# A change to a kernel

A Trainium2 kernel in raw Bass. Each change is traced through the code before it is run; then its result is given, and at the end why.

## The inputs

From the reference program:

~~~python
D_MODEL = 1024
BATCH = 1
SEQ = 512
DEPTH = 1
CHUNK = 64
Q_BLOCK = 128
HEAD_DIM = 64
N_HEADS_SB = 8
N_HEADS_FOX = 8
D_SB = N_HEADS_SB * HEAD_DIM
D_FOX = N_HEADS_FOX * HEAD_DIM
N_BRANCH = 2
IN_SIZES = (D_SB, D_SB, D_SB, D_SB,
            D_FOX, D_FOX, D_FOX, D_FOX,
            N_HEADS_FOX,
            N_BRANCH * D_MODEL)
D_IN = sum(IN_SIZES)
EPS = 1e-6
NEG_BIG = -1e30
N_MEM = 256
MIX_WIDTH = D_MODEL
DA_WIDTH = MIX_WIDTH // 2
CV_WIDTH = MIX_WIDTH - DA_WIDTH
DA_HEADS = 4
DA_VDIM = DA_WIDTH // DA_HEADS
DA_QKDIM = DA_VDIM // 2
ROT_DIM = DA_QKDIM // 4
ROPE_THETA = 500000.0
CV_KERNEL = 31
X_HEADS = 4
X_HEAD_DIM = D_MODEL // X_HEADS
D_FF = 2816
FFN_KERNEL = 3
Q_COLS = DA_HEADS * 2 * DA_QKDIM
K_COLS = DA_HEADS * 2 * DA_QKDIM
V_COLS = DA_HEADS * DA_VDIM
CV_COLS = 2 * CV_WIDTH
IN_COLS = Q_COLS + K_COLS + V_COLS + CV_COLS
_drawn_inputs = setup_inputs
def setup_inputs(seed=0):
    out = dict(first_inputs(seed))
    for name, value in second_inputs(seed + 1).items():
        if name != "x":
            out[name + "_2"] = value
    return out
def setup_inputs(seed=0):
    import zlib
    import numpy as np
    out = dict(_drawn_inputs(seed))
    spreads = {}
    factors = {'norm_g': 5.564,
     'b_gate': 8.0,
     'norm_mix_g_2': 3.1,
     'lam_q1_2': 8.0,
     'lam_k1_2': 2.839,
     'subln_g_2': 5.929,
     'cv_dw_b_2': 3.525,
     'cv_ln_g_2': 6.006,
     'cv_ln_b_2': 6.723,
     'norm_cross_g_2': 8.0,
     'norm_mem_g_2': 8.0,
     'norm_ffn_g_2': 3.988,
     'norm_final_g_2': 2.855}
    for name, (base, spread) in spreads.items():
        noise = np.random.default_rng([zlib.crc32(name.encode()), seed]).standard_normal(out[name].shape)
        drawn = base * np.exp(spread * noise) if base else spread * noise
        out[name] = __import__('jax').numpy.asarray(drawn.astype(out[name].dtype))
    for name, factor in factors.items():
        out[name] = (out[name] * factor).astype(out[name].dtype)
    return out
~~~

## The kernel

This version passes the check below. Parts that the changes do not touch are left out, as marked.

~~~python
from contextlib import ExitStack
import numpy as np
import concourse.bass as bass
from concourse import mybir
F32 = mybir.dt.float32
F32R = mybir.dt.float32r
BF16 = mybir.dt.bfloat16
I32 = mybir.dt.int32
ALU = mybir.AluOpType
ACT = mybir.ActivationFunctionType
AX_X = mybir.AxisListType.X
P = 128
T = 512
# ... lines 14 to 31 left out
N_R = 6
NCON = len(CONSTS) * 128 + 16
def constants():
# ... lines 35 to 51 left out
    out = np.zeros((128, NCON), np.float32)
    for n, name in enumerate(CONSTS):
        o = n * 128 + (16 if n >= N_R else 0)
        out[:, o:o + 128] = c[name]
# ... lines 56 to 62 stand in the diff
        out[g + 8:g + 16, o + 8] = inv
    out[:, o + 9] = EPS
    return out
def masks():
# ... lines 67 to 71 left out
    def up(self, *key):
        self.n += self.step
        if self.counting:
            assert key not in self.value, (self.name, key)
            self.value[key] = self.n
        else:
            assert self.value[key] == self.n, (self.name, key)
        return self.sem, self.step
    def at(self, key):
        return self.value[key]
class Nothing:
    def then_inc(self, sem, n):
        return self
class Engine:
    def __init__(self, e=None):
        self.e, self.passed, self.none = e, {}, Nothing()
    def wait_ge(self, signal, *key):
        if self.e is None:
            return
        n = signal.at(key)
        if self.passed.get(signal.name, 0) < n:
            self.passed[signal.name] = n
            self.e.wait_ge(signal.sem, n)
    def mm(self, out, lhs, rhs, start, stop, skip=False):
        return self.none if self.e is None else self.e.matmul(out, lhs, rhs, start=start, stop=stop,
                                                              skip_group_check=skip)
    def turn(self, out, in_, ident):
        return self.none if self.e is None else self.e.transpose(out, in_, ident)
    def fn(self, out, in_, func, **kw):
        return self.none if self.e is None else self.e.activation(out, in_, func, **kw)
    def tt(self, out, a, b, op):
        return self.none if self.e is None else self.e.tensor_tensor(out, a, b, op)
# ... lines 104 to 109 left out
    def cp(self, out, in_):
        return self.none if self.e is None else self.e.tensor_copy(out, in_)
# ... lines 112 to 115 left out
    def zero(self, out):
        return self.none if self.e is None else self.e.memset(out, 0.0)
    def dma(self, out, in_):
        return self.none if self.e is None else self.e.dma_start(out, in_)
def f32(ap):
    return ap.bitcast(F32)
# ... lines 122 to 124 left out
CW_BEFORE = 4
# ... lines 126 to 133 left out
def unit_order():
# ... lines 135 to 138 left out
    for c, br in ((2, "a"), (3, "a"), (0, "b")):
# ... lines 140 to 150 left out
    done = CW_BEFORE
# ... lines 152 to 167 left out
UNITS = unit_order()
# ... lines 169 to 171 left out
RING = 4
# ... lines 173 to 178 left out
CO = N_R * 128
def build(nc, args):
# ... lines 181 to 184 left out
    def at(name, shape, dt, offset=None):
        nb = int(np.prod(shape[1:])) * (2 if dt == BF16 else 4)
        if offset is None:
            offset = off[0]
            off[0] += (nb + 31) // 32 * 32
        assert offset + nb <= 229344, (name, offset + nb)
        return nc.alloc_sbuf_tensor_at(name, list(shape), dt, offset=offset)
# ... lines 192 to 201 left out
    TM = [at(f"tm{i}", [P, T], F32) for i in range(7)]
    conr = at("conr", [P, CO + 8], F32R)
    con_raw = at("con_raw", [P, NCON - CO], F32)
# ... lines 205 to 216 left out
    a1 = off[0]
# ... lines 218 to 220 left out
    EWh = at("ewh", [P, 1280], F32R)
    EWl = at("ewl", [P, 1280], F32R)
    PTh = at("pth", [P, 4, T], F32R, base)
# ... lines 224 to 230 stand in the diff
    MEMl = at("meml", [P, KC, M], F32R, vb0)
    MSQ = at("msq", [P, KC, M], F32, vb0 + 8192)
    MEMh = at("memh", [P, KC, M], F32R, vb0 + 8192)
# ... lines 234 to 242 left out
    K2 = [[at(f"k2_{i}{x}", [P, T], F32R) for x in range(2)] for i in range(2)]
    Q2 = [[at(f"q2_{i}{x}", [P, T], F32R) for x in range(2)] for i in range(2)]
    QL0 = [[at(f"ql0_{i}{x}", [P, T], F32R) for x in range(2)] for i in range(2)]
    MG2h = at("mg2h", [P, 4, T], F32R, qk0)
# ... lines 247 to 253 stand in the diff
    o_ada += [h0 + 8192, h0 + 12288, h0 + 24576, h0 + 28672] + [a1 + 8192 + 4096 * x for x in range(3)] + [vb0 + 20480]
    ADA = [at(f"ada{j}", [P, U], F32, o) for j, o in enumerate(o_ada)]
    off[0] = a1
    RB = at("rb", [P, T], F32)
# ... lines 258 to 309 left out
    PS = [nc.alloc_psum_tensor(f"ps{i}", [P, T], F32) for i in range(8)]
    signals = []
    def sig(name, step=1):
        signals.append(Signal(name, step))
        return signals[-1]
    l_raw = [sig(f"l_raw{i}", 16) for i in range(RING)]
    l_par, l_x, l_xb, l_cont, l_con, l_msk, l_x2, l_mem, l_pos, l_lam, l_out = (
        sig(n, 16) for n in ("l_par", "l_x", "l_xb", "l_cont", "l_con", "l_msk", "l_x2", "l_mem", "l_pos", "l_lam", "l_out"))
    l_gate = [sig(f"l_gate{i}", 16) for i in range(2)]
    l_kept = [sig(f"l_kept{i}", 16) for i in range(3)]
    l_mout, l_min, l_kv = ([sig(f"{n}{i}", 16) for i in range(2)] for n in ("l_mout", "l_min", "l_kv"))
    l_back = [sig(f"l_back{i}", 16) for i in range(6)]
    l_ada = [*l_back, *l_gate, *l_kept, *l_mout, *l_min, l_kv[0]]
    s_wh, s_wl, s_unit = sig("s_wh"), sig("s_wl"), sig("s_unit")
    s_sq, s_sqhd, s_sqld, s_sum = sig("s_sq"), sig("s_sqhd"), sig("s_sqld"), sig("s_sum")
    s_add, s_root, s_sqrt, s_spread = sig("s_add"), sig("s_root"), sig("s_sqrt"), sig("s_spread")
    s_conr, s_mk, s_mod, s_ada, s_modp, s_modc, s_gain = (
        sig(n) for n in ("s_conr", "s_mk", "s_mod", "s_ada", "s_modp", "s_modc", "s_gain"))
    s_ht, s_hh, s_hl = sig("s_ht"), sig("s_hh"), sig("s_hl")
    s_vh, s_vl, s_qh, s_ql, s_kh, s_kl, s_sz = (
        sig(n) for n in ("s_vh", "s_vl", "s_qh", "s_ql", "s_kh", "s_kl", "s_sz"))
    s_z, s_relu, s_abs, s_exp, s_ln, s_sp, s_sph, s_spl = (
        sig(n) for n in ("s_z", "s_relu", "s_abs", "s_exp", "s_ln", "s_sp", "s_sph", "s_spl"))
# ... lines 333 to 338 stand in the diff
        sig(n) for n in ("s_gl", "s_sg", "s_gp", "s_gs", "s_mh", "s_ml", "s_x"))
    s_fm, s_tab, s_taba, s_taa, s_xn = sig("s_fm"), sig("s_tab"), sig("s_taba"), sig("s_taa"), sig("s_xn")
    s_ux, s_us, s_cp, s_cph, s_cpl, s_pad, s_tap, s_ac = (
        sig(n) for n in ("s_ux", "s_us", "s_cp", "s_cph", "s_cpl", "s_pad", "s_tap", "s_ac"))
    s_rh, s_rl, s_rx, s_rot, s_dh, s_dl, s_yf = (
        sig(n) for n in ("s_rh", "s_rl", "s_rx", "s_rot", "s_dh", "s_dl", "s_yf"))
    l_rot = sig("l_rot", 16)
    s_lnp, s_lnd, s_lny, s_lna, s_ych, s_ycl, s_sub, s_ydh, s_ydl = (
        sig(n) for n in ("s_lnp", "s_lnd", "s_lny", "s_lna", "s_ych", "s_ycl", "s_sub", "s_ydh", "s_ydl"))
    s_mac, s_mx, s_mxh, s_mxl, s_kv = sig("s_mac"), sig("s_mx"), sig("s_mxh"), sig("s_mxl"), sig("s_kv")
    s_ckh, s_ckl, s_cvh, s_cvl, s_cqx, s_cqh, s_cql, s_cn, s_oh, s_ol = (
        sig(n) for n in ("s_ckh", "s_ckl", "s_cvh", "s_cvl", "s_cqx", "s_cqh", "s_cql", "s_cn", "s_oh", "s_ol"))
    s_half = sig("s_half")
    s_cbz, s_cb, s_c0, s_c1, s_c2, s_silu, s_zz, s_zh, s_zl, s_xf = (
        sig(n) for n in ("s_cbz", "s_cb", "s_c0", "s_c1", "s_c2", "s_silu", "s_zz", "s_zh", "s_zl", "s_xf"))
# ... lines 354 to 356 left out
    def con_r(name):
        o = CONSTS.index(name) * 128
        return conr[:, o:o + 128]
# ... lines 360 to 362 left out
        return par_sb[:, POFF[name] + j:POFF[name] + j + n]
    def blocks(ap, m):
        return ap.rearrange("p (m j) -> p m j", m=m)
# ... lines 366 to 371 stand in the diff
        bank = [None] * 8
        def take(b):
            if bank[b]:
                pe.wait_ge(bank[b][0], *bank[b][1])
            bank[b] = None
        def chunks(name, b, ks, first, last, xh, xl, hs, ls, n=T):
# ... lines 378 to 391 left out
        def half(name, part, b, xh, xl, hs, ls, n=T, nk=8):
            ks = range(nk // 2) if part == 0 else range(nk // 2, nk)
            chunks(name, b, ks, part == 0, part == 1, xh, xl, hs, ls, n)
        def hhalf(gen, name, part, b):
# ... lines 396 to 405 left out
        def sums(key, b, ones, p, hs, ls, first, last, n=T):
# ... lines 407 to 423 left out
        def mask(b, c0, m0, *key):
            pe.mm(PS[b][:, c0:c0 + 128], MK[:, 0:128], MK[:, m0:m0 + 128], False, True).then_inc(*s_z.up(*key))
        def mod_end(part, b, ma):
            take(b)
            pe.wait_ge(s_mod, part, 7)
            for f in range(8):
                last = pe.mm(PS[b][:, f:f + 1], ma[:, f * 128:(f + 1) * 128], con_f("one", 1), True, True)
            last.then_inc(*s_modp.up(part))
# ... lines 432 to 451 left out
        bank[7] = (s_sqrt, ("x",))
        spread("x", 7)
        bank[7] = (s_ht, ("1", 7))
# ... lines 455 to 460 left out
        def vproj(br, nm, gen, between=None):
            for u in range(4):
                if between:
                    between(u)
                s = PLACE[nm, u] % RING
                for t in v_rows(br):
                    if u == 0:
                        take(2 + t)
                    pe.wait_ge(s_wh, (nm, u))
                    for kk in range(2):
                        k = 2 * u + kk
                        hh = HH[:, k, t * 128:(t + 1) * 128]
                        hl = HL[:, k, t * 128:(t + 1) * 128]
                        pe.wait_ge(s_hh, gen, k)
                        pe.mm(PS[2 + t][:, :], hh, WH[s][:, kk * T:(kk + 1) * T], k == 0, False)
                        pe.wait_ge(s_wl, (nm, u))
                        pe.mm(PS[2 + t][:, :], hh, WL[s][:, kk * T:(kk + 1) * T], False, False)
                        pe.wait_ge(s_hl, gen, k)
                        last = pe.mm(PS[2 + t][:, :], hl, WH[s][:, kk * T:(kk + 1) * T], False, k == KC - 1)
                    if u == 3 and t != v_rows(br)[3]:
                        last.then_inc(*s_pv.up(br, "v", t))
                last.then_inc(*s_unit.up((nm, u)))
            for t in range(4):
                bank[2 + t] = (s_vl, (br, t))
# ... lines 485 to 510 left out
        def qk_a(h):
# ... lines 512 to 514 left out
            pe.wait_ge(s_fz, "low")
# ... lines 516 to 536 left out
        def pv_a(h):
            c, b = h // 2, 6 + h % 2
            take(b)
            for j in range(4):
                nj = T - 128 * j
                vh, vl = (x[:, j, c * 128:(c + 1) * 128] for x in (VAh, VAl))
                eh, el = (x[:, OFF[j]:OFF[j] + nj] for x in (EWh, EWl))
                pe.wait_ge(s_vl, "a", j)
# ... lines 545 to 549 left out
            last.then_inc(*s_pv.up("a", h))
            bank[b] = (s_gy, ("a", h))
        def forget(u):
# ... lines 553 to 555 left out
            if u == 2:
                pe.wait_ge(s_fd, "log")
# ... lines 558 to 560 left out
            if u == 3:
                pe.wait_ge(s_fd, "turned")
# ... lines 563 to 575 left out
        bank[6] = (s_root, ("mem", "mult"))
# ... lines 577 to 581 left out
        bank[6] = (s_root, ("mem", "out"))
# ... lines 583 to 605 left out
            beside_b(br, c, h // 2, False)
        vproj("b", "bv", "1", forget)
        def qk_b(h):
            c, p, x = h // 2, (h // 2) % 2, h % 2
# ... lines 610 to 621 stand in the diff
            take(b)
            for j in range(nj):
                last = pe.turn(PS[b][:, 128 * j:128 * j + 128], t[:, 128 * j:128 * j + 128], con_f("ident"))
            last.then_inc(*s_turn.up(*key))
            bank[b] = (s_ptl, key)
        def turn_b(h):
            for i in (3, 2, 1, 0):
# ... lines 629 to 644 stand in the diff
        for h in range(8):
            c, even = h // 2 + 1, h % 2 == 0
            if h == 0:
                beside_a("b", c, 4, even)
# ... lines 649 to 651 left out
            elif h:
# ... lines 653 to 691 left out
        def out_proj(nm, gen, banks, xh, xl, hs, ls, following, lead=0, end=None, both=False):
            def add(f):
# ... lines 694 to 723 left out
        bank[6] = (s_root, ("m2", "col"))
        hproj("m", ("u", 4), 1)
        spread("m", 7, sm[:, 64:68], "m2")
        bank[7] = (s_root, ("m", "out"))
# ... lines 728 to 789 left out
        def pv_d(s):
# ... lines 791 to 794 left out
            for j in range(js):
                o = max(0, 128 * j - 256 * q)
                vh, vl = (x[:, j, h * 128:(h + 1) * 128] for x in (V2h, V2l))
                pe.wait_ge(s_vl, "d", j)
# ... lines 799 to 801 left out
            last.then_inc(*s_pv.up("d", s))
# ... lines 803 to 928 left out
        bank[0] = (s_cqx, (0,))
# ... lines 930 to 935 left out
        bank[7] = (s_root, ("c", "out"))
# ... lines 937 to 956 left out
        def pv_c(h):
            p = h % 2
            for g in range(2):
                b = 6 + g
                take(b)
                for m in range(2):
                    vh, vl = (x[p][:, m, 128 * g:128 * g + 128] for x in (CVh, CVl))
# ... lines 964 to 992 left out
        def up(f, b):
            hproj("f", ("up", f), b)
            bank[b] = (s_cb, (f,))
        def down(g, gen=None):
            nk = min(8, 22 - 8 * g)
            zz = [(8 * g + k) % NZ for k in range(nk)]
            def part(f, ks):
# ... lines 1000 to 1027 left out
                pe.mm(PS[b][:, n:n + 1], square_tile(0)[:, 128 * n:128 * n + 128], con_f("one", 1), n == 2 * y, False,
                      skip=True)
            pe.wait_ge(s_sq, "o", 7, y)
            for n in (2 * y, 2 * y + 1):
                last = pe.mm(PS[b][:, n:n + 1], square_tile(7)[:, 128 * n:128 * n + 128], con_f("one", 1), False, True,
                             skip=True)
# ... lines 1034 to 1043 left out
        bank[0] = (s_cb, (0,))
# ... lines 1045 to 1047 left out
        bank[7] = (s_root, ("f", "out"))
# ... lines 1049 to 1093 left out
        c, br = h // 2 + 1, "a"
# ... lines 1095 to 1100 left out
        return 0.125 if br in ("b", "dq") else 1.0
# ... lines 1102 to 1107 left out
    HALVES = ((slice(0, 64), slice(64, 128)), (slice(64, 128), slice(0, 64)))
# ... lines 1109 to 1116 left out
    def scalar_program(act):
        def hi(name):
# ... lines 1119 to 1124 left out
            act.fn(WH[j % RING][:, :], RAW[j % RING][:, :], ACT.Copy).then_inc(*s_wh.up(name))
# ... lines 1126 to 1153 left out
                refill(("av", 0))
                refill(("av", 1))
        def vproj(br, nm, dh):
            for u in range(4):
# ... lines 1158 to 1164 stand in the diff
                            act.wait_ge(s_unit, (nm, 3))
                        if br == "d":
# ... lines 1167 to 1172 stand in the diff
                    refill((nm, u))
        def qk_high(br, c, what, heads=(0, 1)):
            p = c % 2
            act.wait_ge(s_unit, (br + what, c))
            if before_q(br, c):
                act.wait_ge(s_z, *before_q(br, c))
            b = PS[qkz_bank(br, c, what)]
            for x in heads:
                own, other = HALVES[x]
                if what == "k":
                    act.fn(K2[p][x][own, :], b[own, :], ACT.Copy).then_inc(*s_kh.up(br, c, x))
                else:
                    act.fn(Q2[p][x][own, :], b[own, :], ACT.Copy, scale=q_scale(br))
                    act.fn(Q2[p][x][other, :], b[own, :], ACT.Copy, scale=q_scale(br)).then_inc(*s_qh.up(br, c, x))
            if 1 in heads:
# ... lines 1188 to 1238 left out
        for h in range(8):
# ... lines 1240 to 1249 left out
            if h < 4:
                act.wait_ge(s_mx, 2 * h + 1)
                act.fn(MEMh[:, 2 * h:2 * h + 2, :], MEMT[:, 2 * h:2 * h + 2, :], ACT.Copy).then_inc(*s_mxh.up(h))
        refill(("f", 0))
        act.wait_ge(s_fd, "logit")
        act.fn(TM[0][0:8, :], TM[1][0:8, :], ACT.Abs).then_inc(*s_fa.up("abs"))
        act.wait_ge(s_fa, "abs")
# ... lines 1257 to 1263 stand in the diff
                if h:
                    act.wait_ge(s_turn, "b", h - 1, i)
                else:
                    act.wait_ge(s_fd, "ft")
# ... lines 1268 to 1270 left out
            for i in (3, 2, 1, 0):
                n, k = 128 * (i + 1), 4 * h + 3 - i
                act.wait_ge(s_rc, "b", h, i)
                act.fn(TM[3 - i][:, 0:n], TM[3 - i][:, 0:n], ACT.Copy, scale=scol(k, 3)).then_inc(*s_pn.up("b", h, i))
        def turn_b(h):
            for i in (3, 2, 1, 0):
                if h:
                    act.wait_ge(s_pv, "b", h - 1)
                else:
                    act.wait_ge(s_pv, "a", 7)
                act.wait_ge(s_turn, "b", h, i)
# ... lines 1282 to 1287 stand in the diff
            turn_b(h)
            if c < 4:
                qk_high("b", c, "k" if h % 2 else "q")
            if h < 7:
                qk_b(h + 1)
# ... lines 1293 to 1298 stand in the diff
            for n in range(4 * u, 4 * u + 4):
                t = TM[n % 6]
                act.wait_ge(l_back[n % 6], n)
                act.fn(t[:, :], t[:, :], ACT.Sigmoid).then_inc(*s_sg.up(n // 2, n % 2))
        def residual(gen, f, gain, t, before):
            act.wait_ge(s_x, gen, f)
            act.wait_ge(s_unit, before)
            act.fn(HH[:, f, :], X[:, f, :], ACT.Copy, scale=gain).then_inc(*s_hh.up(gen, f))
# ... lines 1307 to 1349 left out
        def dproj(h, step):
# ... lines 1351 to 1354 left out
            if nm == "dk":
                act.wait_ge(l_rot, h, 3)
                act.fn(RTh[:, :], PS[b][:, :], ACT.Copy).then_inc(*s_rh.up(nm, h))
# ... lines 1358 to 1362 left out
            act.fn(RX[:, :], PS[b][:, :], ACT.Copy).then_inc(*s_rh.up(nm, h))
# ... lines 1364 to 1383 left out
        def join_d(n):
            m, t1 = 128 * (n % 4 + 1), TM[3 + n % 2]
            act.wait_ge(s_rc, "d", n, 0)
            act.fn(t1[:, 0:m], t1[:, 0:m], ACT.Copy, scale=scol(2 * n, 3)).then_inc(*s_pn.up("d", n))
        def turn_d(n):
            i, o = n % 4, 128 * (n % 2)
            if n >= 2:
                act.wait_ge(s_pv, "d", n // 2 - 1)
            act.wait_ge(s_turn, "d", n)
            act.fn(ATh[:, 0:i + 1, o:o + 128], PS[6][:, 0:128 * (i + 1)].rearrange("p (j t) -> p j t", j=i + 1),
                   ACT.Copy).then_inc(*s_pth.up("d", n))
        def pv_d(s):
            h, q = s // 2, s % 2
            act.wait_ge(s_xn, 7)
            act.wait_ge(s_pv, "d", s)
            act.fn(YF[:, h, 256 * q:256 * q + 256], PS[7][:, 0:256], ACT.Copy).then_inc(*s_yf.up(s))
# ... lines 1400 to 1405 left out
        def kv(p):
            act.wait_ge(s_unit, kv_units(p)[1])
            act.wait_ge(s_unit, ("dk", 3))
            act.fn(KVT[:, p, :], PS[1][:, :], ACT.Copy).then_inc(*s_kv.up(p))
# ... lines 1410 to 1473 left out
        def k_high(h):
            if h >= 2:
                act.wait_ge(s_z, "c", h - 2, 3)
            act.fn(CKh[h % 2][:, :, :], KV[:, h, :].rearrange("p (g m) -> p g m", g=2), ACT.Copy).then_inc(*s_ckh.up(h))
        def v_high(h):
            if h >= 2:
                act.wait_ge(s_pv, "c", h - 2, 1)
            else:
                act.wait_ge(s_unit, ("wo2", 7))
            act.fn(CVh[h % 2][:, :, :], KV[:, 4 + h, :].rearrange("p (g m) -> p g m", g=2),
                   ACT.Copy).then_inc(*s_cvh.up(h))
# ... lines 1485 to 1517 left out
        def pv_c(h):
            for g in range(2):
                act.wait_ge(s_cql, 2 * h + g)
                act.wait_ge(s_pv, "c", h, g)
                act.fn(Oh[:, 2 * h + g, :], PS[6 + g][:, :], ACT.Copy).then_inc(*s_oh.up(2 * h + g))
# ... lines 1523 to 1597 left out
    def vector_program(dve):
        def split_low(l, src, h, key, s_l):
            dve.tt(l, src, f32(h), ALU.subtract).then_inc(*s_l.up(*key))
        def root_cols(norm, b, t, key, m=4):
# ... lines 1602 to 1605 left out
            dve.red(ncol(norm, m), blocks(t[:, 0:n], m), ALU.add).then_inc(*s_root.up(norm, "col"))
        def cols_out(norm, b, key):
            dve.wait_ge(s_sum, *key)
            dve.cp(ncol(norm), PS[b][:, 0:4]).then_inc(*s_root.up(norm, "col"))
# ... lines 1610 to 1612 left out
        def spread_out(norm, b, d, n=T):
            dve.wait_ge(s_spread, norm)
            dve.cp(d, PS[b][:, 0:n]).then_inc(*s_root.up(norm, "out"))
        def parts_of(key, t, p):
            dve.cp(SQh[p][:, :], t).then_inc(*s_sqhd.up(*key))
            dve.wait_ge(s_sqhd, *key)
            dve.tt(SQl[p][:, :], t, f32(SQh[p][:, :]), ALU.subtract).then_inc(*s_sqld.up(*key))
        def add_square(gen, f, free, x=0, m=1):
            t0, t = square_tile(0, x, m)[:, :], square_tile(f, x, m)[:, :]
            dve.wait_ge(s_sq, gen, f)
            if 0 < f < 7:
                if f > 1:
                    dve.wait_ge(s_add, gen, f - 1)
                dve.tt(t0, t0, t, ALU.add).then_inc(*s_add.up(gen, f))
# ... lines 1627 to 1632 left out
        def mod_step(a, k, ma):
# ... lines 1634 to 1638 left out
            else:
                w = slice(512 if k == 7 and a == 0 else 0, U)
                dve.wait_ge(s_mod, a, k - 1)
                dve.stt(ma[:, w], ADA[j][:, w], pcol("c", k), ma[:, w], ALU.mult, ALU.add).then_inc(*s_mod.up(a, k))
        def mod_pair(a, b):
            g, o = sm[:, 8 + 4 * a:12 + 4 * a], 4 * a
            dve.wait_ge(s_modp, a)
            dve.tt(g, PS[b][:, 0:4], prow("b_ada", 4, 8 + o), ALU.add).then_inc(*s_gain.up("sum", a))
            dve.tt(sm[:, o:o + 4], PS[b][:, 4:8], prow("b_ada", 4, o), ALU.add).then_inc(*s_modc.up(a))
            dve.wait_ge(s_gain, "sum", a)
            dve.ts(g, g, 1.0, ALU.add).then_inc(*s_gain.up("one", a))
            dve.wait_ge(s_gain, "one", a)
            dve.tt(g, g, prow("norm_g", 4, o), ALU.mult).then_inc(*s_gain.up("g", a))
        def mod_out(part, b):
            dve.wait_ge(s_modp, part)
            dve.tt(sm[:, 8 * part:8 * part + 8], PS[b][:, 0:8], prow("b_ada", 8, 8 * part),
                   ALU.add).then_inc(*s_modc.up(part))
# ... lines 1656 to 1660 left out
        def low_row(k):
# ... lines 1662 to 1664 left out
            dve.stt(HL[:, k, :], TM[(3 + k) % 7][:, :], sm[:, k:k + 1], f32(HH[:, k, :]), ALU.add,
                    ALU.subtract).then_inc(*s_hl.up("1", k))
        for k in range(0, KC, 2):
            t = TM[k][:, :]
            dve.wait_ge(s_sq, "x", k + 1)
            dve.tt(t, t, TM[(k + 1) % 7][:, :], ALU.add).then_inc(*s_add.up("x", k))
# ... lines 1671 to 1699 left out
        dve.cp(conr[:, :], CONT[:, :]).then_inc(*s_conr.up(0))
        dve.wait_ge(l_msk, 0)
        dve.cp(MK[:, :], MKR[:, :]).then_inc(*s_mk.up(0))
        def v_low(br, dh, dl):
            for t in v_rows(br):
                dve.wait_ge(s_vh, br, t)
# ... lines 1706 to 1713 stand in the diff
                own, other = HALVES[x]
                if step == 1:
                    dve.wait_ge(s_fz, "low")
                    dve.wait_ge(s_qh, br, c, x)
                    dve.stt(QL0[p][x][own, :], PS[qkz_bank(br, c, "q")][own, :], q_scale(br), f32(Q2[p][x][own, :]),
                            ALU.mult, ALU.subtract).then_inc(*s_ql.up(br, c, x))
# ... lines 1720 to 1729 stand in the diff
                dve.wait_ge(s_gy, br, h)
                if br == "b":
                    dve.wait_ge(s_pv, "a", 7)
                dve.cp(dh[:, c, :], z[:, :]).then_inc(*s_yh.up(br, c))
                dve.wait_ge(s_yh, br, c)
                dve.tt(dl[:, c, :], z[:, :], f32(dh[:, c, :]), ALU.subtract).then_inc(*s_yl.up(br, c))
        def qk_a(h):
            for i in (3, 2, 1, 0):
                n, (s1, s2) = T - 128 * i, sb_pair(h, i)
                dve.wait_ge(s_z, "a", h, i)
                dve.ts(s2, PS[2 + i][:, 0:n], 0.125, ALU.mult, 0.0, ALU.max).then_inc(*s_relu.up(h, i))
                dve.wait_ge(s_relu, h, i)
                dve.stt(s1, s2, -16.0, PS[2 + i][:, 0:n], ALU.mult, ALU.add).then_inc(*s_abs.up(h, i))
            if h:
                pair_low(h - 1)
            for i in (3, 2, 1, 0):
                n, (s1, s2) = T - 128 * i, sb_pair(h, i)
                dve.wait_ge(s_ln, h, i)
                dve.tt(s2, s2, s1, ALU.add).then_inc(*s_sp.up(h, i))
# ... lines 1749 to 1751 left out
                dve.cp(SPh[:, OFF[i]:OFF[i] + n], s2).then_inc(*s_sph.up(h, i))
                dve.wait_ge(s_sph, h, i)
                dve.tt(SPl[:, OFF[i]:OFF[i] + n], s2, f32(SPh[:, OFF[i]:OFF[i] + n]),
                       ALU.subtract).then_inc(*s_spl.up(h, i))
        def cum_a(h):
            for i in (3, 2, 1, 0):
                n, e = T - 128 * i, sb_tile(h, 9 - i)
                dve.wait_ge(s_ew, h, i)
                if h:
                    dve.wait_ge(s_pv, "a", h - 1)
                dve.cp(EWh[:, OFF[i]:OFF[i] + n], e[:, 0:n]).then_inc(*s_ewh.up(h, i))
                dve.wait_ge(s_ewh, h, i)
                dve.tt(EWl[:, OFF[i]:OFF[i] + n], e[:, 0:n], f32(EWh[:, OFF[i]:OFF[i] + n]),
                       ALU.subtract).then_inc(*s_ewl.up(h, i))
# ... lines 1766 to 1774 left out
        dve.red(MAC[:, :], MSQ[:, :, :].rearrange("p k m -> p m k"), ALU.add).then_inc(*s_mac.up(0))
        dve.wait_ge(s_mac, 0)
        dve.cp(MPh[:, :], MAC[:, :]).then_inc(*s_sqhd.up("mem"))
# ... lines 1778 to 1798 left out
        f0, f1 = TM[0][0:8, :], TM[1][0:8, :]
        dve.wait_ge(s_unit, ("f", 0))
        dve.ts(f1, PS[1][0:8, :], pcol("b_forget", 0, 8), ALU.add).then_inc(*s_fd.up("logit"))
        dve.wait_ge(s_fa, "abs")
        dve.wait_ge(s_fd, "logit")
        dve.ts(f1, f1, 0.0, ALU.min).then_inc(*s_fd.up("neg"))
        dve.wait_ge(s_fa, "ln")
        dve.wait_ge(s_fd, "neg")
        dve.tt(f1, f1, f0, ALU.subtract).then_inc(*s_fd.up("log"))
        dve.wait_ge(s_fp, "turn")
# ... lines 1809 to 1821 stand in the diff
        def share(key, k):
            dve.wait_ge(s_pe, *key)
            dve.recip(scol(k, 3), scol(k, 2)).then_inc(*s_rc.up(*key))
# ... lines 1825 to 1829 left out
        def turn_b(h):
            for i in (3, 2, 1, 0):
                o = slice(128 * i, 128 * i + 128)
                dve.wait_ge(s_pth, "b", h, i)
                split_low(PTl[:, 0:i + 1, o], PS[2 + i][:, 0:128 * (i + 1)].rearrange("p (j t) -> p j t", j=i + 1),
                          PTh[:, 0:i + 1, o], ("b", h, i), s_ptl)
        def gate_add(k):
            for x in range(2):
# ... lines 1838 to 1840 left out
                if k == 0:
                    dve.wait_ge(s_pv, "a", 7)
                    dve.ts(o, t[:, :], pcol("c", k), ALU.mult).then_inc(*s_mod.up(*key))
# ... lines 1844 to 1850 stand in the diff
            turn_b(h)
            if c < 4:
                qk_low("b", c, 1 if even else 3)
# ... lines 1854 to 1857 left out
        dve.wait_ge(s_pv, "b", 7)
        mod_out(2, 6)
        for f in range(KC):
# ... lines 1861 to 1867 left out
            dve.tt(t0[:, :], t0[:, :], t1[:, :], ALU.add).then_inc(*s_gs.up(f))
            dve.wait_ge(s_gs, f)
            dve.cp(mg((VBh, MG2h), f), t0[:, :]).then_inc(*s_mh.up(f))
        dve.tt(sm[:, 40:48], prow("final_g", 8), prow("norm_mix_g_2", 8), ALU.mult).then_inc(*s_fm.up(0))
        def tables(n):
            if n == 1:
                dve.wait_ge(l_pos, 0)
                dve.wait_ge(s_unit, ("ob", 3))
                dve.cp(STb[:, :], CT[:, :].bitcast(I32)).then_inc(*s_tab.up(0))
# ... lines 1877 to 1879 left out
                dve.ts(CT[:, :], STb[:, :], float(1 / (2 * np.pi)), ALU.mult, MAGIC, ALU.add).then_inc(*s_tab.up(2))
                dve.wait_ge(s_tab, 2)
                dve.ts(CT[:, :], CT[:, :], MAGIC, ALU.subtract).then_inc(*s_tab.up(3))
            if n == 2:
                dve.wait_ge(s_tab, 3)
                dve.stt(STb[:, :], CT[:, :], -C1, STb[:, :], ALU.mult, ALU.add).then_inc(*s_tab.up(4))
                dve.wait_ge(s_tab, 4)
                dve.stt(STb[:, :], CT[:, :], -C2, STb[:, :], ALU.mult, ALU.add).then_inc(*s_tab.up(5))
            if n == 3:
                dve.wait_ge(s_tab, 5)
                dve.stt(STb[:, :], CT[:, :], -C3, STb[:, :], ALU.mult, ALU.add).then_inc(*s_tab.up(6))
# ... lines 1891 to 1896 left out
                dve.red(sm[:, 26:28], lam(256, 384).rearrange("p (a b) -> p a b", a=2),
                        ALU.add).then_inc(*s_tab.up("l"))
            if n == 4:
                dve.wait_ge(s_taba, "abs")
                dve.ts(CT[:, :], CT[:, :], -1.0, ALU.mult, float(np.pi / 2), ALU.add).then_inc(*s_tab.up("c"))
            if n == 5:
                dve.wait_ge(s_taba, "e")
                dve.tt(sm[:, 30:31], sm[:, 29:30], sm[:, 28:29], ALU.subtract).then_inc(*s_tab.up("d"))
                dve.wait_ge(s_tab, "d")
                dve.ts(sm[:, 24:25], sm[:, 30:31], -LAM_INIT, ALU.add).then_inc(*s_tab.up("nl"))
                dve.ts(sm[:, 25:26], pcol("subln_g_2"), 1.0 - LAM_INIT, ALU.mult).then_inc(*s_tab.up("sg"))
        def rows_low(gen, f, gain):
            dve.wait_ge(s_hh, gen, f)
            dve.stt(HL[:, f, :], X[:, f, :], gain, f32(HH[:, f, :]), ALU.mult, ALU.subtract).then_inc(*s_hl.up(gen, f))
        dve.wait_ge(l_x2, 0)
        dve.wait_ge(s_modc, 2)
        for f in range(KC):
            dve.wait_ge(s_unit, ("wo", f))
            dve.stt(X[:, f, :], PS[f % 3][:, :], sm[:, 16 + f:17 + f], X[:, f, :], ALU.mult,
                    ALU.add).then_inc(*s_x.up("m", f))
# ... lines 1917 to 1944 left out
        def taps(m):
            for n in range(len(taken), min(len(taken) + m, 62)):
# ... lines 1947 to 1951 left out
                if x == 0:
                    dve.ts(AC[j][:, :], i, w, ALU.mult, pcol("cv_dw_b_2", j), ALU.add).then_inc(*s_tap.up(j, x))
                    continue
                dve.wait_ge(s_tap, j, x - 1)
                dve.stt(AC[j][:, :], i, w, AC[j][:, :], ALU.mult, ALU.add).then_inc(*s_tap.up(j, x))
        for j in range(4):
# ... lines 1958 to 1967 left out
            else:
                dve.tt(t1, t1, t2, ALU.mult).then_inc(*s_cp.up(j))
                dve.wait_ge(s_cp, j)
                dve.cp(CPAh[:, j - 2, 30:30 + T], t1).then_inc(*s_cph.up(j))
# ... lines 1972 to 1978 left out
        def dproj(h, step):
# ... lines 1980 to 1988 left out
            if step % 3 == 2:
# ... lines 1990 to 1997 left out
                dve.tt(TM[6][:, :], TM[6][:, :], TM[5][:, :], ALU.add).then_inc(*s_rx.up(nm, h, 3))
                dve.wait_ge(s_rx, nm, h, 3)
                if h >= 2:
                    dve.wait_ge(s_z, "d", 4 * h - 5, 1)
                dve.cp(dh[p][:, :], TM[6][:, :]).then_inc(*s_dh.up(nm, h))
# ... lines 2003 to 2007 left out
        def join_d(n):
# ... lines 2009 to 2015 left out
            dve.stt(t2[:, 0:m], t2[:, 0:m], scol(2 * n + 1, 3), t1[:, 0:m], ALU.mult, ALU.add).then_inc(*s_dn.up(n))
# ... lines 2017 to 2029 left out
        def sub_high(h):
            dve.wait_ge(s_sub, h)
            dve.wait_ge(s_z, "d", 11, 1)
            dve.cp(YDh[:, h, :], YF[:, h, :]).then_inc(*s_ydh.up(h))
# ... lines 2034 to 2109 left out
        for j in range(4):
            dve.wait_ge(s_lna, j)
            dve.cp(YCh[j][:, :], AC[j][:, :]).then_inc(*s_ych.up(j))
# ... lines 2113 to 2115 left out
        def add_out(gen, f, b):
            dve.tt(X[:, f, :], PS[b][:, :], X[:, f, :], ALU.add).then_inc(*s_x.up(gen, f))
# ... lines 2118 to 2136 left out
        def cq(f):
# ... lines 2138 to 2142 left out
            dve.cp(Oh[:, f, :], t).then_inc(*s_cqh.up(f))
# ... lines 2144 to 2194 left out
        def conv(f, n, t):
# ... lines 2196 to 2205 left out
            dve.stt(t, cb[:, 1:1 + T], pcol("ffn_dw_w_2", 44 + f), t, ALU.mult, ALU.add).then_inc(*s_c1.up(f))
            dve.wait_ge(s_c1, f)
            dve.stt(t, cb[:, 0:T], pcol("ffn_dw_w_2", f), t, ALU.mult, ALU.add).then_inc(*s_c2.up(f))
        for g, (n0, n1) in enumerate(((0, 9), (9, 17), (17, 22))):
            for n in range(n0, n1):
# ... lines 2211 to 2219 left out
                dve.cp(ZH[:, n % NZ, :], t2).then_inc(*s_zh.up(n))
# ... lines 2221 to 2225 left out
        def last_add(f, y):
# ... lines 2227 to 2231 left out
            dve.tt(X[:, f, t], PS[half_bank(f, y)][:, 0:256], X[:, f, t], ALU.add).then_inc(*s_x.up("o", f, y))
        def last_sum(f, y):
# ... lines 2234 to 2239 left out
            dve.tt(t0[:, t], t0[:, t], square_tile(f)[:, t], ALU.add).then_inc(*s_add.up("o", f, y))
# ... lines 2241 to 2266 left out
    def pool_program(pool):
        def low(name):
# ... lines 2269 to 2272 left out
            elif j >= N_ADA + 2:
# ... lines 2274 to 2277 left out
            for o in range(0, U, 256):
                w = slice(o, o + 256)
                last = pool.tt(WL[j % RING][:, w], RAW[j % RING][:, w], f32(WH[j % RING][:, w]), ALU.subtract)
# ... lines 2281 to 2284 left out
        def parts(l, src, h, key, s_l):
            pool.tt(l, src, f32(h), ALU.subtract).then_inc(*s_l.up(*key))
        for t in (*QL0[0], *QL0[1]):
            last = pool.zero(f32(t[:, :]))
        last.then_inc(*s_fz.up("low"))
        for j in range(N_ADA, N_ADA + RING):
# ... lines 2291 to 2300 stand in the diff
                    pool.wait_ge(s_mxh, h)
                    parts(MEMl[:, 2 * h:2 * h + 2, :], MEMT[:, 2 * h:2 * h + 2, :], MEMh[:, 2 * h:2 * h + 2, :], (h,), s_mxl)
        for u in range(4):
            refill(("oa", u))
            refill(("ob", u))
            for f in (2 * u, 2 * u + 1):
                pool.wait_ge(s_mh, f)
                pool.wait_ge(s_pv, "b", 7)
                parts(mg((VBl, MG2l), f), TM[2 * (f % 3)][:, :], mg((VBh, MG2h), f), (f,), s_ml)
# ... lines 2310 to 2314 left out
        pool.zero(CPF[:, :, 0:30]).then_inc(*s_pad.up(0))
        pool.zero(f32(CPAh[:, :, 0:30])).then_inc(*s_pad.up(1))
        pool.zero(f32(CPAl[:, :, 0:30])).then_inc(*s_pad.up(2))
        pool.zero(RS[:, :]).then_inc(*s_pad.up(3))
# ... lines 2319 to 2337 left out
        for i in range(4):
            pool.zero(CB[i][:, 0:2]).then_inc(*s_cbz.up(i))
# ... lines 2340 to 2350 left out
    def sync_program(sp):
# ... lines 2352 to 2357 left out
        def gate(k):
            for x in range(2):
                sp.wait_ge(s_pv, "a", 7)
# ... lines 2361 to 2365 left out
        sp.dma(con_raw[:, :], con[:, CO:NCON]).then_inc(*l_con.up(0))
# ... lines 2367 to 2384 left out
        for j in range(N_ADA + RING, len(UNITS)):
            done = UNITS[j - 2 * RING] if j >= 2 * RING else None
# ... lines 2387 to 2394 left out
            if j == PLACE["oa", 0] + 2 * RING:
                sp.wait_ge(s_pv, "b", 7)
# ... lines 2397 to 2405 left out
            if j == N_ADA + RING + 1:
                sp.dma(CONT[:, :], con[:, 0:CO + 8]).then_inc(*l_cont.up(0))
# ... lines 2408 to 2410 left out
            if j == PLACE[gate_unit(5)] + 2 * RING:
                sp.wait_ge(s_mxl, 3)
                sp.dma(kept_m[0, :, :], f32(MEMh[:, :, :]).rearrange("p k m -> p (k m)")).then_inc(*l_mout[0].up(0))
                sp.dma(kept_m[1, :, :], f32(MEMl[:, :, :]).rearrange("p k m -> p (k m)")).then_inc(*l_mout[1].up(0))
            if j == PLACE["dk", 3] + 2 * RING:
                sp.wait_ge(s_unit, ("dk", 3))
                for x, t in enumerate((MTh, MTl)):
                    sp.wait_ge(l_mout[x], 0)
                    sp.dma(f32(t[:, :, :]).rearrange("p k m -> p (k m)"), kept_m[x, :, :]).then_inc(*l_min[x].up(0))
            if j == PLACE["cv", 3, 1] + 2 * RING:
                sp.wait_ge(s_pv, "d", 7)
# ... lines 2422 to 2458 left out
        elif k in ("aq", "ak", "az", "bq", "bk", "bz"):
            o = {"aq": 0, "ak": 512, "az": 1536, "bq": 2048, "bk": 2560, "bz": 3584}[k]
            b = cols(win, o + 128 * u[1])
        elif k in ("av", "bv"):
# ... lines 2463 to 2467 left out
        elif k in ("oa", "ob"):
# ... lines 2469 to 2536 left out
~~~

## The check

Each version is built for the chip and then run in the instruction-level simulator with its race detector on. The run must end, and the outputs must be finite and agree with the reference within bounds. A version can fail by a data race, a semaphore race, a deadlock, NaN or inf, wrong values, a read of memory that it has not written, or a refusal by the build. The simulator fills memory that was never written with NaN and refuses most reads of bytes that still belong to an earlier tile.

## Change 1, to the kernel above

~~~diff
--- before.py
+++ after.py
@@ -56,7 +56,8 @@
     o = N_R * 128
     for h in range(8):
         out[h, o + h] = 1.0
-        out[64 + h, o + h] = 1.0
+        for r in (32, 64, 96):
+            out[r + h, o + h] = 1.0
     inv = np.power(np.float32(500000.0), -(np.arange(0, 16, 2, dtype=np.float32) / np.float32(16)))
     for g in (0, 64):
         out[g:g + 8, o + 8] = -inv
@@ -224,7 +225,9 @@
     PTl = at("ptl", [P, 4, T], F32R, base + 8192)
     VAh = at("vah", [P, 4, T], F32R)
     VAl = at("val", [P, 4, T], F32R)
+    KF = [at(f"kf{x}", [P, T], F32R, a1 + 4096 + 8192 * x + 6144) for x in range(2)]
     vb0 = off[0]
+    VB = at("vb", [P, 4, 2 * T], F32R, vb0)
     VBh = at("vbh", [P, 4, T], F32R)
     VBl = at("vbl", [P, 4, T], F32R)
     MEMT = at("memt", [P, KC, M], F32, vb0)
@@ -247,7 +250,7 @@
     MG2l = at("mg2l", [P, 4, T], F32R, qk0 + 8192)
     CONT = at("cont", [P, CO + 8], F32, qk0)
     SZ = [at(f"sz{i}", [P, T], F32) for i in range(2)]
-    FT = at("ft", [P, T], F32R)
+    FO = at("fo", [64, T], F32)
     MA = at("ma", [P, U], F32, a1)
     MA2 = at("ma2", [P, U], F32, a1 + 4096)
     o_ada = [h0, h0 + 4096, h0 + 16384, h0 + 20480] + [w0 + 16384 * x + 4096 * y for x in (1, 2) for y in (2, 3)]
@@ -333,6 +336,7 @@
     s_cum, s_ew, s_ewh, s_ewl, s_pv, s_gy, s_yh, s_yl = (
         sig(n) for n in ("s_cum", "s_ew", "s_ewh", "s_ewl", "s_pv", "s_gy", "s_yh", "s_yl"))
     s_fz, s_fd, s_fa, s_fp = sig("s_fz"), sig("s_fd"), sig("s_fa"), sig("s_fp")
+    s_hot, s_kf, s_half_out, s_fold = sig("s_hot"), sig("s_kf"), sig("s_half_out"), sig("s_fold")
     s_bias, s_pe, s_rc, s_pn, s_dn = sig("s_bias"), sig("s_pe"), sig("s_rc"), sig("s_pn"), sig("s_dn")
     s_turn, s_pth, s_ptl = sig("s_turn"), sig("s_pth"), sig("s_ptl")
     s_gl, s_sg, s_gp, s_gs, s_mh, s_ml, s_x = (
@@ -366,6 +370,10 @@
     def ident(m):
         return con_f("ident").unsqueeze(1).to_broadcast([P, m, 128])
     eps = con_raw[:, 9:10]
+    def heads(tile, t, part):
+        return tile[:, t, :].rearrange("p (h x d) -> p h x d", h=8, x=2)[:, :, part, :]
+    def per_head(bank):
+        return bank[:, :].rearrange("p (h d) -> p h d", h=8)
     def mg(tiles, k):
         return tiles[0][:, k, :] if k < 4 else tiles[1][:, k - 4, :]
     def tensor_program(pe):
@@ -610,12 +618,13 @@
             pe.wait_ge(s_ql, "b", c, x)
             pe.wait_ge(s_kl, "b", c, x)
             pe.wait_ge(s_fd, "ft")
+            pe.wait_ge(s_kf, c, x)
+            pe.wait_ge(s_hot, c)
             for i in (3, 2, 1, 0):
                 b, n, w = 2 + i, 128 * (i + 1), slice(i * 128, (i + 1) * 128)
                 take(b)
                 pe.mm(PS[b][:, 0:n], Q2[p][x][:, w], K2[p][x][:, 0:n], True, False)
-                pe.mm(PS[b][:, 0:n], QL0[p][x][:, w], K2[p][x][:, 0:n], False, False)
-                pe.mm(PS[b][:, 0:n], conr[0:72, CO + h:CO + h + 1].to_broadcast([72, 128]), FT[0:72, 0:n], False, False)
+                pe.mm(PS[b][:, 0:n], QL0[p][x][:, w], KF[x][:, 0:n], False, False)
                 mask(b, 128 * i, 256, "b", h, i)
                 bank[b] = (s_pe, ("b", h, i))
         def turn(b, nj, t, *key):
@@ -629,16 +638,15 @@
                 pe.wait_ge(s_pn, "b", h, i)
                 turn(2 + i, i + 1, TM[3 - i], "b", h, i)
         def pv_b(h):
-            c, b = h // 2, 6 + h % 2
+            b = 6 + h % 2
             take(b)
             for i in (3, 2, 1, 0):
                 pe.wait_ge(s_ptl, "b", h, i)
             for j in range(4):
-                vh, vl = (x[:, j, c * 128:(c + 1) * 128] for x in (VBh, VBl))
+                both = VB[:, j, 128 * h:128 * h + 128]
                 pe.wait_ge(s_vl, "b", j)
-                pe.mm(PS[b][:, 128 * j:T], vh, PTh[:, j, 128 * j:T], j == 0, False)
-                pe.mm(PS[b][:, 128 * j:T], vh, PTl[:, j, 128 * j:T], False, False)
-                last = pe.mm(PS[b][:, 128 * j:T], vl, PTh[:, j, 128 * j:T], False, j == 3)
+                pe.mm(PS[b][:, 128 * j:T], both, PTh[:, j, 128 * j:T], j == 0, False)
+                last = pe.mm(PS[b][:, 128 * j:T], both, PTl[:, j, 128 * j:T], False, j == 3)
             last.then_inc(*s_pv.up("b", h))
             bank[b] = (s_gy, ("b", h))
         qk_b(0)
@@ -1158,7 +1166,8 @@
                 if u == 3:
                     for t in v_rows(br):
                         if br == "b":
-                            act.wait_ge(l_mout[t // 2], 0)
+                            act.wait_ge(l_mout[0], 0)
+                            act.wait_ge(l_mout[1], 0)
                         if t != v_rows(br)[3]:
                             act.wait_ge(s_pv, br, "v", t)
                         else:
@@ -1167,6 +1176,8 @@
                             act.wait_ge(s_root, "m2", "cols")
                             act.fn(dh[:, t, :], PS[2 + t][:, :], ACT.Copy,
                                    scale=sm[:, 64 + t:65 + t]).then_inc(*s_vh.up(br, t))
+                        elif br == "b":
+                            act.fn(heads(VB, t, 0), per_head(PS[2 + t]), ACT.Copy).then_inc(*s_vh.up(br, t))
                         else:
                             act.fn(dh[:, t, :], PS[2 + t][:, :], ACT.Copy).then_inc(*s_vh.up(br, t))
                 if nm != "av" or u >= 2:
@@ -1257,7 +1268,7 @@
         act.fn(TM[0][0:8, :], TM[0][0:8, :], ACT.Exp, scale=-1.0).then_inc(*s_fa.up("exp"))
         act.wait_ge(s_fa, "exp")
         act.fn(TM[0][0:8, :], TM[0][0:8, :], ACT.Ln, bias=1.0).then_inc(*s_fa.up("ln"))
-        vproj("b", "bv", VBh)
+        vproj("b", "bv", None)
         def qk_b(h):
             for i in (3, 2, 1, 0):
                 n, k = 128 * (i + 1), 4 * h + 3 - i
@@ -1282,6 +1293,11 @@
                 act.fn(PTh[:, 0:i + 1, 128 * i:128 * i + 128],
                        PS[2 + i][:, 0:128 * (i + 1)].rearrange("p (j t) -> p j t", j=i + 1),
                        ACT.Copy).then_inc(*s_pth.up("b", h, i))
+        def low_half(h):
+            if h:
+                act.wait_ge(s_fold, h - 1)
+            act.wait_ge(s_pv, "b", h)
+            act.fn(FO[:, :], PS[6 + h % 2][64:128, :], ACT.Copy).then_inc(*s_half_out.up(h))
         qk_b(0)
         for h in range(8):
             c, even = h // 2 + 1, h % 2 == 0
@@ -1293,6 +1309,7 @@
             if c < 4 and not even:
                 z_gate("b", c)
             gate(h + 8)
+            low_half(h)
         for u in range(4):
             refill(("oa", u))
             refill(("ob", u))
@@ -1706,8 +1723,16 @@
                 if br == "d":
                     dve.stt(dl[:, t, :], PS[2 + t][:, :], sm[:, 64 + t:65 + t], f32(dh[:, t, :]), ALU.mult,
                             ALU.subtract).then_inc(*s_vl.up(br, t))
+                elif br == "b":
+                    split_low(heads(VB, t, 1), per_head(PS[2 + t]), heads(VB, t, 0), (br, t), s_vl)
                 else:
                     split_low(dl[:, t, :], PS[2 + t][:, :], dh[:, t, :], (br, t), s_vl)
+        def key_copy(c, x):
+            own = HALVES[x][0]
+            dve.wait_ge(s_kh, "b", c, x)
+            if c:
+                dve.wait_ge(s_z, "b", 2 * c - 1, 0)
+            dve.cp(KF[x][own, :], K2[c % 2][x][own, :]).then_inc(*s_kf.up(c, x))
         def qk_low(br, c, step, heads=(0, 1)):
             p = c % 2
             for x in heads:
@@ -1720,10 +1745,17 @@
                 if step == 3:
                     dve.wait_ge(s_kh, br, c, x)
                     split_low(K2[p][x][other, :], PS[qkz_bank(br, c, "k")][own, :], K2[p][x][own, :], (br, c, x), s_kl)
+                    if br == "b" and c:
+                        key_copy(c, x)
         def gate_y(br, h, dh, dl):
             c, z = h // 2, SZ[(h // 2) % 2]
             r = 64 * (h % 2)
             dve.wait_ge(s_pv, br, h)
+            if br == "b":
+                dve.wait_ge(s_half_out, h)
+                o = PS[6 + h % 2]
+                dve.tt(o[r:r + 64, :], o[0:64, :], FO[:, :], ALU.add).then_inc(*s_fold.up(h))
+                dve.wait_ge(s_fold, h)
             dve.wait_ge(s_sz, br, c)
             dve.tt(z[r:r + 64, :], PS[6 + h % 2][r:r + 64, :], z[r:r + 64, :], ALU.mult).then_inc(*s_gy.up(br, h))
             if h % 2:
@@ -1809,13 +1841,17 @@
         dve.cp(TM[0][:, 0:32], PS[1][:, 0:32]).then_inc(*s_fd.up("turned"))
         dve.wait_ge(s_fp, "sum")
         dve.ts(f1, PS[1][0:8, :], -1.0, ALU.mult).then_inc(*s_fd.up("f"))
-        dve.wait_ge(s_fz, 0)
+        dve.wait_ge(s_fz, "keys")
         dve.wait_ge(s_fd, "f")
-        dve.cp(FT[0:8, :], f1).then_inc(*s_fd.up("fh"))
+        dve.cp(KF[1][0:8, :], f1).then_inc(*s_fd.up("fh"))
+        dve.cp(KF[0][64:72, :], f1).then_inc(*s_fd.up("fh0"))
         dve.wait_ge(s_fd, "fh")
-        dve.tt(f0, f1, f32(FT[0:8, :]), ALU.subtract).then_inc(*s_fd.up("fl"))
+        dve.tt(f0, f1, f32(KF[1][0:8, :]), ALU.subtract).then_inc(*s_fd.up("fl"))
         dve.wait_ge(s_fd, "fl")
-        dve.cp(FT[64:72, :], f0).then_inc(*s_fd.up("ft"))
+        dve.cp(KF[1][32:40, :], f0).then_inc(*s_fd.up("fl1"))
+        dve.cp(KF[0][96:104, :], f0).then_inc(*s_fd.up("ft"))
+        for x in range(2):
+            key_copy(0, x)
         def top(key, k, b, n):
             dve.wait_ge(s_z, *key)
             dve.red(scol(k, 1), PS[b][:, 0:n], ALU.max, negate=True).then_inc(*s_bias.up(*key))
@@ -1844,7 +1880,7 @@
                 else:
                     dve.wait_ge(s_mod, 2, k - 1)
                     dve.stt(o, t[:, :], pcol("c", k), o, ALU.mult, ALU.add).then_inc(*s_mod.up(*key))
-        v_low("b", VBh, VBl)
+        v_low("b", None, None)
         qk_b(0)
         for h in range(8):
             c, even = h // 2 + 1, h % 2 == 0
@@ -2291,10 +2327,24 @@
             low(UNITS[j])
         for name in FIRST:
             refill(name)
-        pool.zero(f32(FT[:, :])).then_inc(*s_fz.up(0))
+        def hot(c, *done):
+            pool.wait_ge(s_z, *done, 0)
+            for x in range(2):
+                other, h = HALVES[x][1], 2 * c + x
+                last = pool.cp(QL0[c % 2][x][other, :], conr[other, CO + h:CO + h + 1].to_broadcast([64, T]))
+            last.then_inc(*s_hot.up(c))
         for name in UNITS[N_ADA:PLACE["oa", 0]]:
             if name in FIRST:
                 continue
+            if name == ("f", 0):
+                pool.wait_ge(s_pv, "a", 7)
+                for x in range(2):
+                    last = pool.zero(f32(KF[x][HALVES[x][1], :]))
+                last.then_inc(*s_fz.up("keys"))
+                hot(0, "a", 5)
+                hot(1, "a", 7)
+            if name in (("bq", 2), ("bq", 3)):
+                hot(name[1], "b", 2 * name[1] - 3)
             refill(name)
             for h in range(4):
                 if name == gate_unit(h):
~~~

### Trace

1. Hunks in order.
- Constants: one-hot for head h now at rows h, 32+h, 64+h, 96+h of column CO+h.
- New aliases: `KF[x]` at a1+4096+8192x+6144, 2048 B each; `VB` [P,4,1024] at vb0.
- `FT` replaced by `FO` [64,T] F32, same 2048 B.
- New signals s_hot, s_kf, s_half_out, s_fold; views `heads`, `per_head`.
- PE qk_b: waits s_kf, s_hot; two matmuls merged into QL0 x KF.
- PE pv_b: stationary `both`, 128 columns of VB (64 high, 64 low), banks 6/7.
- ACT vproj: waits both l_mout, writes VB high; `low_half` copies PSUM rows 64:128 to FO.
- DVE: VB low, `key_copy`, the fold in gate_y, forget rows written into KF.
- Pool: zero of KF moved to unit ("f",0) behind s_pv("a",7); `hot` writes QL0 other halves.

2. Whose bytes does KF take? VAh and VAl are the two bump allocations before vb0, 8192 B each. KF[0] spans a1+10240..12288 and KF[1] a1+18432..20480, 8192 apart, each the last 2048 B of an 8192 block starting at a1+4096. Printed EWh/EWl are 5120 B each, 10240 together, and lines 218 to 220 are left out, so the offset of VAh cannot be formed. The formula fits either row 3 of PTh/PTl or of VAh/VAl. With `base` = a1+4096, KF[0] is PTh[:,3,:] and KF[1] is PTl[:,3,:] in full, since each row j is 512 x 4 = 2048 B and 6144 = 3 x 2048. ADA aliases at a1+8192+4096x do not settle it.

3. Test of the PT reading. EWh, EWl are followed directly by VAh. If a1 opened with a 4096 B tile (MA at a1 is [P,U] 4096 B, MA2 at a1+4096), then base region would hold SPh, SPl, EWh, EWl: 4 x 5120 = 20480 B. So a1 + 20480 = SPh, SPl, EWh, EWl if lines 218 to 220 are `base`, SPh, SPl, giving base = a1. Then PTh = a1..a1+8192, PTl = a1+8192..16384, VAh = a1+20480. KF[0] at a1+10240..12288 would be PTl row 1 (8192+2048 = 10240). That row is written each head by `split_low(PTl[:, 0:i + 1, o], ...)` for i>=1, columns 128..512. KF[1] at a1+18432..20480 would lie in the tail of EWl only, free after pv_a(7).

4. Is base = a1 supported? ACT `act.wait_ge(s_pv, "a", 7)` before the first PTh write shows PT aliases the a-branch tiles (SP/EW). Three omitted lines: a base line and two tiles fit exactly `base = off[0]`, SPh, SPl. With a1 = off[0] on line 217, base = a1 would then be a duplicate name. The alternative is one tile of 4096 B, `base`, then SP pair on one line, or two SZ-like items. Then base = a1+4096, and KF would be row 3 of PTh and PTl, whose columns 384..512 are written. Neither layout leaves both KF tiles clear of PT. The gate_add tile `o` and MA live at a1..a1+4096 during branch b (`if k == 0: dve.wait_ge(s_pv, "a", 7)`), so PT cannot start at a1 if MA is `o`; with MA at a1..a1+4096, base = a1+4096 fits, PT filling a1+4096..a1+20480. The line that sets `base` is left out, yet the arithmetic `a1 + 4096 + 8192 * x` mirrors `base`, `base + 8192`.

5. Following that layout. KF[x] = row 3 of PTh/PTl, bytes 6144..8192, columns 0..511. PT row j is used only at columns 128j..T: `PTh[:, j, 128 * j:T]`. Row 3 uses columns 384..511, bytes 7680..8192. Free space in row 3 is 1536 B, and KF needs 2048 B. ACT turn_b i=3 writes `PTh[:, 0:4, 384:512]`, all 128 partitions, over KF[0][:, 384:512]. DVE writes PTl[:,3,384:512] over KF[1][:, 384:512].

6. Order for h=0. qk_b(0) reads KF[0][:, 0:512] at i=3. ACT's PTh write waits s_turn("b",0,3), which follows the PE read, so that pair is ordered. DVE turn_b(0) writes PTl row 3 over KF[1] columns 384..511 after key_copy(0,1) and the forget rows. qk_b(1) then reads KF[1][:, 0:512]. If PE issues qk_b(1) before pv_b(0), is the DVE PTl write ordered against it? PE qk_b(1) does take(5) on bank (s_ptl, ("b",0,3)) set in `turn`, so the read follows the write. The read is ordered and sees probability residuals in place of keys and forget terms for keys 384..511.

7. Later heads. key_copy(1,x) writes KF[x][own,:] after s_z("b",1,0). pv_b(1) reads PTh/PTl row 3; key_copy(1,·) sits in `qk_low("b", c, 3)` at h=1 after DVE turn_b(1). It would overwrite PTl[64:128,3,384:512] and PTh[0:64,3,384:512] while pv_b(1), released by s_ptl, reads them. key_copy waits only s_kh and s_z, none of them after pv_b(1): an unordered write against a PE read, under this layout. At start, key_copy(0,x) and pool's zero follow s_pv("a",7), closed.

8. Confidence in the layout. The author chose 6144 deliberately; were the PT layout packed otherwise the clash would vanish, but the printed shape is [P,4,T]. If the region were 4096 larger or base differed, KF could be clear; the deciding lines are left out. Under base = a1 KF[0] also collides, with PTl row 1.

9. Merged matmul. QL0 other half holds one-hot at relative rows h and 32+h; KF[0] rows 64:72, 96:104 and KF[1] rows 0:8, 32:40 hold fh and fl. Own halves give ql x kh. The maths matches.

10. hot(c). hot(0) waits s_z("a",5,0) but pool already waited s_pv("a",7); conr read by pool is covered transitively through PE. hot(2) waits s_z("b",1,0), last reader of QL0[0]; hot(3) waits ("b",3,0). The `s_fz` "keys" key matches. Closed.

11. Fold. ACT reads bank rows 64:128, DVE waits s_half_out, writes r:r+64, waits s_fold. One PSUM input only, fp32 write. ACT waits s_fold(h-1) before reusing FO. PE take(b) waits s_gy. ACT low_half(h) comes after qk_b(h+1), whose scaling waits s_rc from DVE; whether DVE's gate_y(h) precedes that is in omitted lines, so a cycle cannot be shown.

12. VB. vb0..+16384 interleaved covers MEMl and MEMh; both l_mout waits added. DVE low follows s_vh. Closed.

13. Weighing. Both layouts consistent with the printed offsets put at least one KF tile over live PT bytes. If no read is refused first, the unordered key_copy(1,x) against pv_b(1) is met during the run, before outputs are compared. The forecast is a data race, resting partly on an unseen `base`.

Verdict before the run: it fails with a data race (chance of passing: 22 in 100).

### Result

The version failed with a data race.

~~~text
RaceCondition: Serialization hazard (Pool instruction with Q7 core 4 writing SBUF partitions 64-79 then Pool instruction with Q7 core 0 writing SBUF partitions 64-79): the earlier instruction is Pool instruction #137 and engine Pool is only synchronized with Pool instructions through #121 when the current instruction issues; two Q7 cores both reading, or both writing, the same 16 SBUF partitions at the same time can corrupt data and hang the Pool engine (seen on trn2 hardware). Make the Pool engine wait for the earlier instruction's completion before it issues the current one.
Earlier instruction:
I-12303 :  PL TensorTensor out=[dt.float32r@wl2_59_set+768:[[1024, 128], [1, 256]]] in=[dt.float32@raw2_51_set+768:[[1024, 128], [1, 256]], dt.float32@wh2_55_set+768:[[1024, 128], [1, 256]]] op=AluOpType.subtract  update:S[s_wl]++1
Current instruction:
I-12305 :  PL Memset wait:S[s_pv]>=11 out=[dt.float32@kf0_97_set+32768:[[512, 64], [1, 512]]] mode=Const constant=0 
~~~

## Trying a fix

The message names Pool #137, the last 256-column slice of `low` (`wl2`), which covers all 128 partitions, so core 4 writes 64-79. The current memset is `pool.zero(f32(KF[x][HALVES[x][1], :]))` at x = 0: 64 rows starting at partition 64, counted from there, so core 0 writes 64-79. Its `s_pv` wait orders PE, while Pool is known complete only through #121. The change's half-height zero set this off. `hot` repeats it: its x = 0 copy writes and reads rows 64:128 beside full-height subtractions, and nothing waits before the next `refill`. A repair needs a full-height zero, and, if the copies stay on Pool, a Pool completion wait or an explicit drain between each copy starting at 64 and the full-height subtractions around it. Running x = 1 first serves as that fence: it starts at partition 0 and needs no key from a left-out line.

~~~diff
--- before.py
+++ after.py
@@ -620,5 +620,5 @@
             pe.wait_ge(s_fd, "ft")
             pe.wait_ge(s_kf, c, x)
-            pe.wait_ge(s_hot, c)
+            pe.wait_ge(s_hot, c, 0)
             for i in (3, 2, 1, 0):
                 b, n, w = 2 + i, 128 * (i + 1), slice(i * 128, (i + 1) * 128)
@@ -2330,8 +2330,9 @@
         def hot(c, *done):
             pool.wait_ge(s_z, *done, 0)
-            for x in range(2):
+            for x in (1, 0):
                 other, h = HALVES[x][1], 2 * c + x
-                last = pool.cp(QL0[c % 2][x][other, :], conr[other, CO + h:CO + h + 1].to_broadcast([64, T]))
-            last.then_inc(*s_hot.up(c))
+                pool.cp(QL0[c % 2][x][other, :],
+                        conr[other, CO + h:CO + h + 1].to_broadcast([64, T])).then_inc(*s_hot.up(c, x))
+                pool.wait_ge(s_hot, c, x)
         for name in UNITS[N_ADA:PLACE["oa", 0]]:
             if name in FIRST:
@@ -2340,5 +2341,5 @@
                 pool.wait_ge(s_pv, "a", 7)
                 for x in range(2):
-                    last = pool.zero(f32(KF[x][HALVES[x][1], :]))
+                    last = pool.zero(f32(KF[x][:, :]))
                 last.then_inc(*s_fz.up("keys"))
                 hot(0, "a", 5)
~~~

Full-height zeros keep each core on its own partitions, and both own halves are filled later by `key_copy`, behind the `keys` wait. In `hot`, the start-0 copy drains earlier Pool work before the start-64 copy, and the second wait guards the next `refill`. PE now waits for the x = 0 count, the later one. No space is added. The main risk is a fault hidden so far: `KF` may lie over live `PTh` or `PTl` bytes, depending on the left-out `base`. Chance of passing: 57 in 100.

The patched version passed the check.

The pass confirms the patch in the simulator; the patched version was not run on a chip. It cures the fault and keeps the change's design. "A repair needs a full-height zero" is too strong: a Pool completion wait before the half-height memset also answers the message. The `hot` fences were never tested alone, so the runs do not show that each is needed. The feared clash of `KF` with `PTh` or `PTl` was a guess about the left-out `base`, and none was reported.

## Why change 1 failed

The rule that decides the case is in the message: two Q7 cores must not both read, or both write, the same 16 partitions at once, even in different tensors. The Trainium skill, GPSIMD Engine Reference, says that consecutive Pool instructions are no barrier between cores. Before the change, `pool.zero(f32(FT[:, :]))` started at partition 0, so each core kept to its own partitions. The message reports corruption and hangs on trn2 hardware.

The trace in hindsight. The trace foretold the right kind of failure by a wrong cause; no step checked the start partition of the new Pool memset. Steps 7 and 13 decided it with an alias race resting on the left-out `base`. The patched version keeps the `KF` offsets and `key_copy` unchanged and passes, so step 7's "an unordered write against a PE read" and step 13's "at least one KF tile over live PT bytes" fail, as does step 6's "sees probability residuals in place of keys". The layout followed in step 5, with its writes "over KF[0][:, 384:512]" and "over KF[1][:, 384:512]", falls with them. Step 7 also calls "pool's zero" closed because it follows `s_pv("a",7)`; that is the instruction that failed. Step 10, "Closed", tested the waits of `hot` on other engines but not the order between Pool instructions, and missed that for x=0 it starts at partition 64. The pass settles step 11's open cycle in the simulator.

To carry over. When a change adds, moves or resizes a GpSimd compute instruction, compare the start partitions of its operands with those of the Pool instructions before and after it.
